# A change to a kernel

A Trainium2 kernel in Tile. Each change is traced through the code before it is run; then its result is given, and at the end why.

## The inputs

From the reference program:

~~~python
D_MODEL = 2048
BATCH = 1
SEQ = 256
DEPTH = 1
LRU_W = D_MODEL // 2
LRU_BLOCKS = 8
LRU_BW = LRU_W // LRU_BLOCKS
CONV_W = 4
LRU_C = 8.0
ATT_DV = 128
ATT_DQK = ATT_DV // 2
ATT_HEADS = (D_MODEL - LRU_W) // ATT_DV
ATT_QK = 2 * ATT_HEADS * ATT_DQK
ATT_V = ATT_HEADS * ATT_DV
MIX_W = LRU_W + ATT_V
IN_W = 2 * LRU_W + 2 * ATT_QK + ATT_V
Q_BLOCK = 128
REL_BUCKETS = 32
REL_MAX_DIST = 128
FFN_HIDDEN = int(math.ceil(8 * D_MODEL / 3 / 256)) * 256
PLE_DIM = 256
LN_EPS = 1e-5
ALPHA = (2 * DEPTH) ** 0.25
BETA = (8 * DEPTH) ** -0.25
kernel_name = "hymba_rglru_diffattn_deepnorm_ple"
_first_inputs = setup_inputs
_narrow_inputs = setup_inputs
~~~

The reference program's inputs, by name, type and shape:

~~~text
x: float32 [1, 256, 2048]
p: float32 [1, 1, 256, 256]
w_in: float32 [1, 2048, 5120]
conv_w: float32 [1, 4, 1024]
conv_b: float32 [1, 1024]
lru_wa: float32 [1, 8, 128, 128]
lru_ba: float32 [1, 8, 128]
lru_wx: float32 [1, 8, 128, 128]
lru_bx: float32 [1, 8, 128]
lru_lambda: float32 [1, 1024]
diff_lq1: float32 [1, 64]
diff_lk1: float32 [1, 64]
diff_lq2: float32 [1, 64]
diff_lk2: float32 [1, 64]
diff_subln_g: float32 [1, 128]
rel_bias: float32 [32, 8]
w_out: float32 [1, 2048, 2048]
ln1_g: float32 [1, 2048]
ln1_b: float32 [1, 2048]
w_ffn_gate: float32 [1, 2048, 5632]
w_ffn_up: float32 [1, 2048, 5632]
w_ffn_down: float32 [1, 5632, 2048]
ln2_g: float32 [1, 2048]
ln2_b: float32 [1, 2048]
w_ple_gate: float32 [1, 2048, 2048]
b_ple_gate: float32 [1, 2048]
w_ple_proj: float32 [1, 256, 2048]
ln3_g: float32 [1, 2048]
ln3_b: float32 [1, 2048]
~~~

## The kernel

This version passes the check below.

~~~python
import math
from contextlib import ExitStack
import numpy as np
import concourse.bass as bass
import concourse.tile as tile
from concourse import mybir
from concourse._compat import with_exitstack
from concourse.masks import make_identity
F32 = mybir.dt.float32
F32R = mybir.dt.float32r
BF16 = mybir.dt.bfloat16
AF = mybir.ActivationFunctionType
ALU = mybir.AluOpType
AX = mybir.AxisListType
PSUM = bass.MemoryType.PSUM
DRAM = bass.MemoryType.DRAM
P = 128
D = 2048
S = 256
KT = D // P
NB = 8
H = 8
FH = 5632
FT = FH // P
PLE = 256
EPS = 1e-5
ALPHA = 2 ** 0.25
LAM_INIT = 0.8 - 0.6 * math.exp(0.0)
SUB_SCALE = 1.0 - LAM_INIT
NBUCKET = 32
MAXDIST = 128
NEG = -1e37
FPARTS = ((0, 16), (16, 16), (32, 12))
RW = 384
WARM = 8
XCHUNKS = ((0, 1), (1, 1), (2, 2), (4, 2), (6, 2), (8, 2), (10, 2), (12, 2), (14, 2))
FIRST = 3
BUFS = 3
NORM1 = ("H s0 H", "u00 u01", "z00", "z01 H", "t01 t00 s1 x02", "l00", "v10 l01 x11 H u10 t02",
         "y02 z10 H", "u03 v01 t11 z03 L L l02 t03", "v11 u13 l03 z13 L", "t10 y11 v12 v00", "u12 z12",
         "l10 t12 l11 v13 L t13 l12", "L H l13 v03", "v02 L", "H", "P", "r02 r11 E")
NORM2 = ("s0 H", "", "u00 x01 z00 H", "t00 L t01 u02", "y01 x03 l00 H z02", "t02", "s1 l01",
         "L x10 L l02 H L", "x12 u11 t10", "y10 z11 l10", "t12 t11", "l11 y12 H u13 z13",
         "l12 t03 y03 r10", "H P", "l03 L t13 l13", "r01", "L r12 r03")
NSM = 32 + 8 * 4 + 1 + 64
PAIRS = KT // 2
SEVEN = 2
class Stream:
    def __init__(self, nc, pool, srcs, after_load, sevens):
        self.nc, self.pool, self.srcs, self.after_load = nc, pool, srcs, after_load
        self.sevens = sevens
        self.order = [(n, j) for n in range(len(srcs)) for j in range(4 if n in sevens else 2)]
        self.place = {key: i for i, key in enumerate(self.order)}
        self.sums, self.sums_pool = {}, None
        self.loaded = self.released = self.his = self.los = 0
        self.freed = self.seen = 0
        self.w32, self.parts, self.jobs, self.spare = {}, {}, [], []
        self.unit = 0
        self.held = False
    def split(self, hi, lo, src):
        self.nc.scalar.copy(hi, src)
        self.nc.vector.tensor_tensor(lo, src, hi.bitcast(F32), ALU.subtract)
    def new_load(self, w=None):
        w = w if w is not None else self.pool.tile([P, 2048], F32, tag="w32", name="w32", bufs=BUFS)
        self.w32[self.loaded] = w
        self.loaded += 1
        return w
    def new_half(self):
        i = self.his
        if len(self.order) - i <= len(self.spare):
            wh, wl = self.spare[len(self.order) - i - 1]
        else:
            wh = self.pool.tile([P, 1024], F32R, tag="wh", name="wh", bufs=2 * BUFS)
            wl = self.pool.tile([P, 1024], F32R, tag="wl", name="wl", bufs=2 * BUFS)
        self.parts[self.order[i]] = wh, wl
        self.his += 1
        return wh, wl
    def load(self):
        while self.loaded < min(max(self.released, FIRST) + BUFS, len(self.srcs)):
            n = self.loaded
            w = self.new_load()
            if isinstance(self.srcs[n], tuple):
                for i, src in enumerate(self.srcs[n]):
                    dst = w[:, i * 1024:(i + 1) * 1024].rearrange("p (f c) -> p f c", f=4)
                    self.nc.sync.dma_start(dst, src)
            else:
                for c in (slice(0, 1024), slice(1024, 2048)) if n == FIRST else (slice(0, 2048),):
                    self.nc.sync.dma_start(w[:, c], self.srcs[n][:, c])
            if n in self.after_load:
                self.after_load[n]()
    def blocks(self, n):
        return self.w32[n].rearrange("p (g f k c) -> p g f k c", g=2, f=4, k=2)
    def source(self, i):
        n, j = self.order[i]
        if n in self.sevens and j:
            if j == 1:
                return self.blocks(n)[:, 1, :, 1, :], 512
            return self.sums[n][:, (j - 2) * 1024:(j - 1) * 1024], 1024
        return self.w32[n][:, j * 1024:j * 1024 + 1024], 1024
    def shaped(self, t, src, cols):
        return t[:, :cols].rearrange("p (f c) -> p f c", f=4) if cols == 512 else t
    def add_up(self, n, j):
        add = lambda out, a, b: self.nc.vector.tensor_tensor(out, a, b, ALU.add)
        b = self.blocks(n)
        if j == 0:
            self.sums[n] = self.sums_pool.tile([P, 2048], F32, tag="T", name="sums", bufs=2)
        t = self.sums[n].rearrange("p (i f c) -> p i f c", i=4, f=4)
        if j == 0:
            w = self.w32[n]
            diagonal = bass.AP(w.tensor, w.offset, [w.ap[0], [1024 + P, 2], [2 * P, 4], [1, P]])
            add(t[:, 0:2], diagonal, b[:, 1, :, 0, :].unsqueeze(1).broadcast_to([P, 2, 4, P]))
        else:
            t1, t2, t4 = t[:, 0], t[:, 2], t[:, 3]
            add(t2, t1, b[:, 1, :, 1, :])
            add(t4, t2, b[:, 0, :, 1, :])
    def prepare_lo(self):
        n, j = self.order[self.los]
        wh, wl = self.parts[n, j]
        src, cols = self.source(self.los)
        wh, wl = (self.shaped(t, src, cols) for t in (wh, wl))
        self.nc.vector.tensor_tensor(wl, src, wh.bitcast(F32), ALU.subtract)
        self.released += j == 1
        self.los += 1
        self.load()
    def prepare_hi(self):
        n, j = self.order[self.his]
        src, cols = self.source(self.his)
        wh, wl = self.new_half()
        self.nc.scalar.copy(self.shaped(wh, src, cols), src)
        if n in self.sevens and j < 2:
            self.add_up(n, j)
    def room(self):
        spare = len(self.spare) if len(self.order) - self.his <= len(self.spare) else 0
        return self.his < min(self.seen + 2 * BUFS + spare, len(self.order)) and self.order[self.his][0] < self.loaded
    def prepare(self):
        if self.los < self.his:
            self.prepare_lo()
        self.load()
        if self.room():
            self.prepare_hi()
    def tick(self, prepare=True):
        for job in list(self.jobs):
            job[0] -= 1
            if job[0] <= 0:
                try:
                    job[0] = next(job[1]) or 1
                except StopIteration:
                    self.jobs.remove(job)
        if prepare and not self.held:
            self.prepare()
        self.seen = self.freed
    def start(self, job, wait=1):
        self.jobs.append([wait, job])
    def half(self, n, j):
        i = self.place[n, j]
        while i >= 2 * FIRST and self.los <= i:
            self.prepare()
        return self.parts[n, j]
    def free(self, n=1):
        self.freed += n
    def take(self, n=1):
        self.unit += n
        return self.unit - n
@with_exitstack
def tile_hybrid_layer(ctx: ExitStack, tc: tile.TileContext, t: dict):
    nc = tc.nc
    const = ctx.enter_context(tc.tile_pool(name="const", bufs=1))
    dram = ctx.enter_context(tc.tile_pool(name="dram", bufs=1, space=DRAM))
    wp = ctx.enter_context(tc.tile_pool(name="wp", bufs=1))
    act = ctx.enter_context(tc.tile_pool(name="act", bufs=1))
    pm = ctx.enter_context(tc.tile_pool(name="pm", bufs=4, space=PSUM))
    pa = ctx.enter_context(tc.tile_pool(name="pa", bufs=1, space=PSUM))
    OUT01 = [(blk, kq) for kq in (0, 2, 1, 3) for blk in range(2)]
    srcs = [t["w_a"][b] for b in range(NB)]
    srcs += [t["w_v"][blk, kq] for blk in range(2) for kq in range(4)]
    for h in range(H):
        srcs += [t["w_a"][i + h] for i in (16, 24, 8)]
    srcs += [t["w_out"][blk, kq] for blk, kq in OUT01]
    srcs += [t["w_out"][blk, kq] for blk in (2, 3) for kq in range(4)]
    srcs += [t["w_pp"][u] for u in range(2)]
    sevens = set()
    for f0, nf in FPARTS:
        for f in range(f0, f0 + nf, 4):
            sevens.update(range(len(srcs) + PAIRS - SEVEN, len(srcs) + PAIRS))
            srcs += [tuple(t[w][f:f + 4, :, 2 * P * j:2 * P * (j + 1)].rearrange("f p c -> p f c")
                           for w in ("w_gate", "w_up")) for j in range(PAIRS)]
        srcs += [t["w_down"][f0 // 4 + kq, blk] for blk in range(4) for kq in range(nf // 4)]
    srcs += [t["w_pg"][blk, kq] for blk in range(4) for kq in range(4)]
    after_load = {}
    st = Stream(nc, wp, srcs, after_load, sevens)
    def bank(name):
        return pm.tile([P, 512], F32, tag="mm", name=name)
    def aux(name):
        return pa.tile([P, 512], F32, tag="aux", name=name, bufs=2)
    def feature_rows(ps, n, xhl, k0, k1):
        for k in range(k0, k1):
            wh, wl = st.half(n, k // 8)
            c = slice((k % 8) * P, (k % 8 + 1) * P)
            nc.tensor.matmul(ps, wh[:, c], xhl[:, k, :], start=(k == 0), stop=False)
            nc.tensor.matmul(ps[:, :S], wl[:, c], xhl[:, k, :S], start=False, stop=(k == KT - 1))
    def feature_major(xhl, name, units=1):
        n = st.take(units)
        pss = [bank(name) for _ in range(units)]
        for q in range(4):
            for u, ps in enumerate(pss):
                feature_rows(ps, n + u, xhl, 4 * q, 4 * q + 4)
                st.free(q % 2)
                st.tick()
        return pss if units > 1 else pss[0]
    def gather(out, ps):
        nc.scalar.copy(out, ps[:, S:])
        yield
        nc.vector.tensor_tensor(out, ps[:, :S], out, ALU.add)
    def token_rows(ps, n, ahl, i, k, h, first, last, cols=slice(0, 512)):
        wh, wl = st.half(n, i // 2)
        c = slice((i % 2) * 512 + cols.start, (i % 2) * 512 + cols.stop)
        ah = ahl[:, k, h * P:(h + 1) * P]
        al = ahl[:, k, S + h * P:S + (h + 1) * P]
        nc.tensor.matmul(ps, ah, wh[:, c], start=first, stop=False)
        nc.tensor.matmul(ps, ah, wl[:, c], start=False, stop=False)
        nc.tensor.matmul(ps, al, wh[:, c], start=False, stop=last)
    def token_major(ps, ahl, kq, first, last):
        n = st.take()
        for i in range(4):
            for h in range(2):
                token_rows(ps[h], n, ahl, i, 4 * kq + i, h, first and i == 0, last and i == 3)
            st.free(i % 2)
            st.tick()
    def token_halves(ps, ahl, kqs, first, last, then=None):
        n = st.take(len(kqs))
        for h in range(2):
            for u, kq in enumerate(kqs):
                for i in range(4):
                    f = first and u == 0 and i == 0
                    e = last and u == len(kqs) - 1 and i == 3
                    token_rows(ps[h], n + u, ahl, i, 4 * kq + i, h, f, e)
                    if i % 2:
                        st.free(h)
                        st.tick()
            if h == 0 and then is not None:
                next(then)
                st.start(then)
    mixer = ExitStack()
    mx = mixer.enter_context(tc.tile_pool(name="mx", bufs=1))
    zero = const.tile([P, 512], BF16, name="zero")
    nc.vector.memset(zero, 0.0)
    wps = bank("wps")
    for i in range(WARM):
        nc.tensor.matmul(wps, zero[:, :P], zero, start=True, stop=True)
    small = const.tile([P, NSM], F32, name="small")
    lq = const.tile([P, 4, 64], F32, name="lq")
    oh = mx.tile([NBUCKET, RW], F32, tag="sc", name="oh", bufs=2)
    rb = mx.tile([NBUCKET, H], F32, name="rb")
    conv_w = small[:, 0:32].rearrange("p (b t) -> p b t", t=4)
    conv_b, lru_ba, lru_bx, lru_lam = (small[:, 32 + 8 * i:40 + 8 * i] for i in range(4))
    ln_cols = {n: small[:, 33 + 32 * n:65 + 32 * n].rearrange("p (a k) -> p a k", k=KT) for n in (1, 2)}
    ident = const.tile([P, P], F32, name="ident")
    make_identity(nc, ident)
    neghalf = const.tile([P, 2], F32, name="neghalf")
    nc.gpsimd.memset(neghalf, -0.5)
    tiny = const.tile([P, 1], F32, name="tiny")
    nc.gpsimd.memset(tiny, 2.0 ** -100)
    xhl = act.tile([P, KT, 2 * S], F32R, tag="B", name="xhl")
    xs = [mx.tile([P, 8, S], F32, tag=g, name="xs") for g in ("xc", "ga")]
    wg = []
    def load_gates():
        wg.append(mx.tile([P, NB, 2 * P], F32, tag="bt", name="wg"))
        nc.sync.dma_start(wg[0], t["lru_w"])
    def load_small():
        nc.sync.dma_start(small, t["small"])
        nc.sync.dma_start(lq, t["lqk"].partition_broadcast(P))
        nc.sync.dma_start(oh, t["onehot"])
        nc.sync.dma_start(rb, t["rel_bias"])
    after_load[FIRST] = load_small
    after_load[FIRST + 2] = load_gates
    w0 = act.tile([P, FIRST, 2048], F32, tag="A", name="w0")
    w32 = [st.new_load(w0[:, u, :]) for u in range(FIRST)]
    parts = [[st.new_half() for _ in range(2)] for _ in range(FIRST)]
    x8 = [xs[k0 // 8][:, k0 % 8:k0 % 8 + n, :] for k0, n in XCHUNKS]
    for (k0, n), x in zip(XCHUNKS, x8):
        c = slice(k0 * P, (k0 + n) * P)
        nc.sync.dma_start(x, t["xT"][:, k0:k0 + n, :])
        nc.sync.dma_start(w0[:, :, c], t["w_a"][0:FIRST, :, c].rearrange("u p c -> p u c"))
    st.load()
    first = [bank("xr") for _ in range(FIRST)]
    n0 = st.take(FIRST)
    for (k0, n), x in zip(XCHUNKS, x8):
        ks = slice(k0, k0 + n)
        st.split(xhl[:, ks, :S], xhl[:, ks, S:], x)
        for u in range(FIRST):
            c = slice(k0 * P, (k0 + n) * P)
            cw = slice((k0 % 8) * P, (k0 % 8 + n) * P)
            wh, wl = parts[u][k0 // 8]
            st.split(wh[:, cw], wl[:, cw], w32[u][:, c])
        for u, ps in enumerate(first):
            feature_rows(ps, n0 + u, xhl, k0, k0 + n)
            if (k0 + n) % 8 == 0:
                st.free()
            if k0 + n > 8:
                st.tick(prepare=False)
    st.los = 2 * FIRST
    st.released = FIRST
    g08 = const.tile([P, 1], F32, name="g08")
    sp = const.tile([P, 8, NB], F32, name="sp")
    sp4, spm8 = sp[:, 5, :], sp[:, 6, :]
    lt = const.tile([P, 2, 64], F32, name="lt")
    ls = const.tile([P, 4], F32, name="ls")
    neglam = ls[:, 3:4]
    def small_values():
        e, s, s2, pz, q = (sp[:, i, :] for i in range(5))
        nc.scalar.activation(e, lru_lam, AF.Abs)
        nc.scalar.activation(e, e, AF.Exp, scale=-1.0)
        nc.vector.tensor_tensor(lt, lq[:, 0:2, :], lq[:, 2:4, :], ALU.mult)
        nc.vector.reduce_sum(ls[:, 0:2], lt, AX.X)
        nc.scalar.activation(ls[:, 0:2], ls[:, 0:2], AF.Exp)
        yield
        nc.vector.tensor_scalar(g08, small[:, 64:65], SUB_SCALE, None, ALU.mult)
        nc.vector.tensor_tensor(ls[:, 2:3], ls[:, 1:2], ls[:, 0:1], ALU.subtract)
        nc.vector.tensor_scalar(neglam, ls[:, 2:3], LAM_INIT, None, ALU.subtract)
        nc.vector.tensor_scalar(s, e, 2.0, None, ALU.add)
        nc.vector.reciprocal(s, s)
        yield
        nc.vector.tensor_tensor(s, s, e, ALU.mult)
        nc.vector.tensor_tensor(s2, s, s, ALU.mult)
        nc.vector.tensor_scalar(pz, s2, 1.0 / 17, None, ALU.mult)
        for d in (15, 13, 11, 9, 7, 5, 3):
            if d in (13, 9, 5):
                yield
            nc.vector.scalar_tensor_tensor(pz, pz, 1.0 / d, s2, ALU.add, ALU.mult)
        yield
        nc.vector.scalar_tensor_tensor(pz, pz, 1.0, s, ALU.add, ALU.mult)
        nc.vector.tensor_scalar(q, lru_lam, -1.0, 0.0, ALU.mult, ALU.max)
        nc.vector.scalar_tensor_tensor(q, pz, 2.0, q, ALU.mult, ALU.add)
        yield
        nc.vector.tensor_scalar(sp4, q, 4.0, None, ALU.mult)
        nc.vector.tensor_scalar(spm8, q, -8.0, None, ALU.mult)
    st.start(small_values(), 2)
    rv = mx.tile([H, RW], F32, tag="sc", name="rv", bufs=2)
    rd = dram.tile([H, P, RW], F32, name="rd")
    rd1 = dram.tile([H, RW], F32, name="rd1")
    def relative_bias():
        rps = aux("rps")
        nc.tensor.matmul(rps[:H, :RW], rb, oh, start=True, stop=True)
        yield
        nc.vector.tensor_copy(rv[:, :S], rps[:H, :S])
        nc.vector.memset(rv[:, S:], NEG)
        nc.gpsimd.dma_start(rd1, rv)
        nc.gpsimd.dma_start(rd, rd1.unsqueeze(1).broadcast_to([H, P, RW]))
    xc = mx.tile([P, NB, S], F32, tag="xc", name="xc")
    ga = mx.tile([P, NB, S], F32, tag="ga", name="ga")
    th = mx.tile([P, NB, S], F32, name="th")
    def lru_gates():
        whl = act.tile([P, 2, NB, 2 * P], F32R, tag="A", name="whl")
        for b in range(NB):
            x, y = th[:, b, :], xc[:, b, :]
            nc.scalar.activation(y, x, AF.Identity, bias=conv_b[:, b:b + 1], scale=conv_w[:, b, 3:4])
            for i in range(1, 4):
                yield
                nc.vector.scalar_tensor_tensor(y[:, i:], x[:, :S - i], conv_w[:, b, 3 - i:4 - i], y[:, i:],
                                               ALU.mult, ALU.add)
            yield
            yhl = mx.tile([P, 2, S], F32R, tag="yhl", name="yhl", bufs=2)
            nc.scalar.copy(yhl[:, 0, :], y)
            nc.scalar.copy(whl[:, 0, b, :], wg[0][:, b, :])
            yield
            nc.vector.tensor_tensor(yhl[:, 1, :], y, yhl[:, 0, :].bitcast(F32), ALU.subtract)
            nc.vector.tensor_tensor(whl[:, 1, b, :], wg[0][:, b, :], whl[:, 0, b, :].bitcast(F32), ALU.subtract)
            st.start(lru_gate(b, y, yhl, whl[:, :, b, :]), 5)
    def lru_gate(b, y, yhl, whl):
        gp = aux("gp").rearrange("p (a b) -> p a b", a=2)
        for i in range(2):
            c = slice(i * P, (i + 1) * P)
            nc.tensor.matmul(gp[:, i, :], whl[:, 0, c], yhl[:, 0, :], start=True, stop=False)
            nc.tensor.matmul(gp[:, i, :], whl[:, 1, c], yhl[:, 0, :], start=False, stop=False)
            nc.tensor.matmul(gp[:, i, :], whl[:, 0, c], yhl[:, 1, :], start=False, stop=True)
        yield
        g = ga[:, b, :]
        gx = mx.tile([P, S], F32, tag="gl", name="gx", bufs=2)
        nc.scalar.activation(g, gp[:, 0, :], AF.Sigmoid, bias=lru_ba[:, b:b + 1])
        nc.scalar.activation(gx, gp[:, 1, :], AF.Sigmoid, bias=lru_bx[:, b:b + 1])
        nc.scalar.activation(th[:, b, :], g, AF.Tanh, scale=sp4[:, b:b + 1])
        yield
        nc.vector.tensor_tensor(y, y, gx, ALU.mult)
        if b == NB - 1:
            st.start(recurrence())
    def recurrence():
        for i in range(2):
            c = slice(i * 4, i * 4 + 4)
            nc.scalar.activation(th[:, c, :], th[:, c, :], AF.Sqrt, bias=tiny[:, 0:1])
            yield
        for b in range(NB + 3):
            if b < NB:
                nc.scalar.activation(ga[:, b, :], ga[:, b, :], AF.Exp, scale=spm8[:, b:b + 1])
            if 0 < b <= NB:
                c = b - 1
                nc.vector.scalar_tensor_tensor(th[:, c, :], ga[:, c, :], 1.0, th[:, c, :], ALU.add, ALU.mult)
            if 1 < b <= NB + 1:
                c = b - 2
                nc.vector.tensor_tensor(th[:, c, :], th[:, c, :], xc[:, c, :], ALU.mult)
            if 2 < b:
                c = b - 3
                nc.vector.tensor_tensor_scan(xc[:, c, :], ga[:, c, :], th[:, c, :], 0.0, ALU.mult, ALU.add)
            yield 2
    for b in range(FIRST):
        st.start(gather(th[:, b, :], first[b]), 1 + b)
    st.start(lru_gates(), 8)
    for b in range(FIRST, NB):
        st.start(gather(th[:, b, :], feature_major(xhl, "xr")))
    v = mx.tile([P, 2, H * P], F32, name="v")
    def keep_values(blk, ps):
        for h in range(2):
            nc.scalar.copy(v[:, h, blk * 512:(blk + 1) * 512], ps[h])
            yield
    bt = None
    for blk in range(2):
        ps = [bank("vps") for _ in range(2)]
        for kq in range(4):
            token_major(ps, xhl, kq, kq == 0, kq == 3)
            if blk == 0 and kq == 0:
                st.start(relative_bias())
            if blk == 1 and kq == 0:
                bt = mx.tile([P, H, S], F32, tag="bt", name="bt")
                nc.gpsimd.dma_start(bt, bass.AP(rd.tensor, 127, [[RW - 1, P], [P * RW, H], [1, S]]))
        st.start(keep_values(blk, ps))
    mhl = act.tile([P, KT, 2 * S], F32R, tag="A", name="mhl")
    def lru_out(b, ps):
        yg = mx.tile([P, S], F32, tag="yg", name="yg", bufs=2)
        yield from gather(yg, ps)
        yield
        g = mx.tile([P, S], F32, tag="gl", name="gl", bufs=2)
        nc.scalar.activation(g, yg, AF.Square)
        yield
        nc.vector.tensor_scalar(g, g, 0.044715, 1.0, ALU.mult, ALU.add)
        nc.vector.tensor_tensor(g, g, yg, ALU.mult)
        yield
        nc.scalar.activation(g, g, AF.Tanh, scale=math.sqrt(2.0 / math.pi))
        yield
        nc.vector.scalar_tensor_tensor(g, g, 1.0, yg, ALU.add, ALU.mult)
        nc.vector.scalar_tensor_tensor(g, xc[:, b, :], 0.5, g, ALU.mult, ALU.mult)
        yield
        nc.scalar.copy(mhl[:, b, :S], g)
        yield
        nc.vector.tensor_tensor(mhl[:, b, S:], g, mhl[:, b, :S].bitcast(F32), ALU.subtract)
    SEG = ((0, 0, P), (1, P, S))
    khl = mx.tile([P, 2, 2, S], F32R, name="khl")
    for j in range(2):
        r = slice(64 - j * 64, 128 - j * 64)
        for i in range(2):
            nc.vector.tensor_copy(khl[r, i, j, :], zero[r, :S])
    def attention(h, qps, kps):
        qT = mx.tile([P, S], F32, tag="qT", name="qT")
        qhl = mx.tile([P, 2, S], F32R, tag="yhl", name="qhl", bufs=2)
        yield from gather(qT, qps)
        yield
        nc.scalar.copy(qhl[:, 0, :], qT)
        yield
        nc.vector.tensor_tensor(qhl[:, 1, :], qT, qhl[:, 0, :].bitcast(F32), ALU.subtract)
        yield
        kT = mx.tile([P, S], F32, tag="kT", name="kT")
        yield from gather(kT, kps())
        yield
        ds = [slice(j * 64, (j + 1) * 64) for j in range(2)]
        for j, r in enumerate(ds):
            nc.scalar.copy(khl[r, 0, j, :], kT[r, :])
        yield
        for j, r in enumerate(ds):
            nc.vector.tensor_tensor(khl[r, 1, j, :], kT[r, :], khl[r, 0, j, :].bitcast(F32), ALU.subtract)
        yield 2
        sps = pa.tile([P, 2, 512], F32, tag="sc", name="sps")
        for i, n in enumerate((P, S)):
            out = sps[:, i, :2 * n].rearrange("p (a b) -> p a b", a=2)
            qh, ql = (qhl[:, a, i * P:(i + 1) * P] for a in range(2))
            kh, kl = (khl[:, a, :, :n] for a in range(2))
            nc.tensor.matmul(out, qh, kh, start=True, stop=False)
            nc.tensor.matmul(out, qh, kl, start=False, stop=False)
            nc.tensor.matmul(out, ql, kh, start=False, stop=True)
        yield
        sc = mx.tile([P, 2, P + S], F32, tag="sc", name="sc", bufs=2)
        sm = mx.tile([P, 3, 4], F32, tag="st", name="sm", bufs=2)
        for i, o, n in SEG:
            nc.vector.scalar_tensor_tensor(
                sc[:, :, o:o + n], sps[:, i, :2 * n].rearrange("p (a b) -> p a b", a=2), 0.125,
                bt[:, h, S - n:].unsqueeze(1).broadcast_to([P, 2, n]), ALU.mult, ALU.add)
            nc.vector.tensor_reduce(sm[:, 0, 2 * i:2 * i + 2], sc[:, :, o:o + n], AX.X, ALU.max, negate=True)
            yield
        for i, o, n in SEG:
            for j in range(2):
                c = 2 * i + j
                nc.scalar.activation(sc[:, j, o:o + n], sc[:, j, o:o + n], AF.Exp,
                                     bias=sm[:, 0, c:c + 1], accum_out=sm[:, 1, c:c + 1])
            yield
        nc.vector.reciprocal(sm[:, 2, :], sm[:, 1, :])
        at = mx.tile([P, P + S], F32, tag="at", name="at", bufs=2)
        for i, o, n in SEG:
            c = 2 * i
            nc.vector.tensor_scalar(sc[:, 1, o:o + n], sc[:, 1, o:o + n], sm[:, 2, c + 1:c + 2], neglam,
                                    ALU.mult, ALU.mult)
            nc.vector.scalar_tensor_tensor(at[:, o:o + n], sc[:, 0, o:o + n], sm[:, 2, c:c + 1],
                                           sc[:, 1, o:o + n], ALU.mult, ALU.add)
        yield 3
        tps = aux("tps")
        for i in range(3):
            nc.tensor.transpose(tps[:, i * P:(i + 1) * P], at[:, i * P:(i + 1) * P], ident)
        yield
        aT = mx.tile([P, 3, P], F32, tag="aT", name="aT")
        nc.scalar.copy(aT, tps[:, :3 * P].rearrange("p (a b) -> p a b", b=P))
        yield 2
        ops = aux("ops")
        hc = slice(h * P, (h + 1) * P)
        nc.tensor.matmul(ops[:, 0:P], aT[:, 0, :], v[:, 0, hc], start=True, stop=True)
        nc.tensor.matmul(ops[:, P:S], aT[:, 1, :], v[:, 0, hc], start=True, stop=False)
        nc.tensor.matmul(ops[:, P:S], aT[:, 2, :], v[:, 1, hc], start=False, stop=True)
        yield
        o = mx.tile([P, 2, P], F32, tag="o", name="o", bufs=2)
        rs = mx.tile([P, 2], F32, tag="rs", name="rs", bufs=2)
        for i in range(2):
            nc.scalar.activation(o[:, i, :], ops[:, i * P:(i + 1) * P], AF.Square, accum_out=rs[:, i:i + 1])
        nc.gpsimd.tensor_scalar(rs, rs, 1.0 / P, EPS, ALU.mult, ALU.add)
        nc.gpsimd.tensor_tensor(rs, rs, neghalf, ALU.pow)
        yield 2
        for i in range(2):
            nc.vector.tensor_scalar(o[:, i, :], ops[:, i * P:(i + 1) * P], rs[:, i:i + 1], None, ALU.mult)
        yield 2
        ups = aux("ups")
        for i in range(2):
            nc.tensor.transpose(ups[:, i * P:(i + 1) * P], o[:, i, :], ident)
        yield
        hi = mhl[:, NB + h, :S]
        nc.scalar.activation(hi, ups[:, :S], AF.Copy, scale=g08[:, 0:1])
        yield
        nc.vector.scalar_tensor_tensor(mhl[:, NB + h, S:], ups[:, :S], g08[:, 0:1], hi.bitcast(F32),
                                       ALU.mult, ALU.subtract)
    for h in range(H):
        qps = feature_major(xhl, "q")
        kps = []
        st.start(attention(h, qps, lambda kps=kps: kps[0]))
        kps.append(feature_major(xhl, "k"))
        ps = feature_major(xhl, "yg")
        st.start(lru_out(h, ps))
    out01 = [[bank("ops") for _ in range(2)] for _ in range(2)]
    for blk, kq in OUT01[:-2]:
        token_major(out01[blk], mhl, kq, kq == 0, False)
    assert not st.jobs
    mixer.close()
    late = ctx.enter_context(tc.tile_pool(name="late", bufs=1))
    z = late.tile([P, 2, D], F32, name="z")
    for i in range(4):
        c = slice(i * 512, (i + 1) * 512)
        nc.gpsimd.dma_start(z[:, :, c], t["x"][:, :, c])
    def load_gb(n):
        gb = late.tile([P, 2, D], F32, tag="gb", name="gb")
        nc.gpsimd.dma_start(gb[:, 0, :], t[f"ln{n}_g"].partition_broadcast(P))
        nc.gpsimd.dma_start(gb[:, 1, :], t[f"ln{n}_b"].partition_broadcast(P))
        return gb[:, 0, :], gb[:, 1, :]
    def tmp(name):
        return late.tile([P, 512], F32, tag="tmp", name=name, bufs=7)
    def new_stats():
        return late.tile([P, 2, 5, 6], F32, tag="stats", name="stats", bufs=2)
    def norm_scale(stats, h, n=4):
        mv = late.tile([P, 5], F32, tag="mv", name="mv", bufs=2)
        nc.vector.bn_aggr(mv[:, 0:2], stats[:, h, 0:n])
        nc.gpsimd.tensor_scalar(mv[:, 2:3], mv[:, 1:2], 1.0, EPS, ALU.mult, ALU.add)
        nc.gpsimd.tensor_tensor(mv[:, 3:4], mv[:, 2:3], neghalf[:, 0:1], ALU.pow)
        nc.gpsimd.tensor_scalar(mv[:, 4:5], mv[:, 0:1], mv[:, 3:4], -1.0, ALU.mult, ALU.mult)
        return mv[:, 0:1], mv[:, 3:4], mv[:, 4:5]
    def norm_apply(h, blks, mv, gb):
        mu, rstd, _ = mv
        us = []
        for blk in blks:
            c = slice(blk * 512, (blk + 1) * 512)
            us.append(tmp("u"))
            nc.vector.scalar_tensor_tensor(us[-1], z[:, h, c], mu, gb[0][:, c], ALU.subtract, ALU.mult)
        for blk, u in zip(blks, us):
            c = slice(blk * 512, (blk + 1) * 512)
            nc.vector.scalar_tensor_tensor(z[:, h, c], u, rstd, gb[1][:, c], ALU.mult, ALU.add)
    def residual(h, blk, ps, scale, stats=None):
        c = slice(blk * 512, (blk + 1) * 512)
        if scale:
            nc.vector.scalar_tensor_tensor(z[:, h, c], z[:, h, c], ALPHA, ps, ALU.mult, ALU.add)
        else:
            nc.vector.tensor_tensor(z[:, h, c], z[:, h, c], ps, ALU.add)
        if stats is not None:
            nc.vector.bn_stats(stats[:, h, blk, :], z[:, h, c])
    def residuals(blk, ps, scale, stats=None):
        for h in range(2):
            residual(h, blk, ps[h], scale, stats)
            yield
    def norm_to(script, xhl, pss, scale, stats, gb, cols, then=None):
        mvs, us, tps = {}, {}, {}
        st.held = True
        def step(what, h, b):
            mu, rstd, nmr = mvs.get(h, (None, None, None))
            c = slice(b * 512, (b + 1) * 512)
            ks = slice(b * 4, b * 4 + 4)
            hi, lo = (xhl[:, ks, i + h * P:i + h * P + P] for i in (0, S))
            if what == "s":
                residual(h, 3, pss[h], scale, stats)
                mvs[h] = norm_scale(stats, h)
            elif what == "u":
                us[h, b] = tmp("u")
                nc.vector.scalar_tensor_tensor(us[h, b], z[:, h, c], mu, gb[0][:, c], ALU.subtract, ALU.mult)
            elif what == "z":
                nc.vector.scalar_tensor_tensor(z[:, h, c], us[h, b], rstd, gb[1][:, c], ALU.mult, ALU.add)
            elif what == "x":
                nc.scalar.activation(z[:, h, c], z[:, h, c], AF.Identity, bias=nmr, scale=rstd)
                us[h, b] = None
            elif what == "t":
                tp = aux("tp")
                for i in range(4):
                    k = b * 4 + i
                    nc.tensor.transpose(tp[:, i * P:(i + 1) * P], z[:, h, k * P:(k + 1) * P], ident)
                tps[h, b] = tp.rearrange("p (a b) -> p a b", b=P)
                if us[h, b] is not None:
                    nc.scalar.copy(hi, tps[h, b])
            elif what == "y":
                y = tmp("y").rearrange("p (a b) -> p a b", b=P)
                for i, k in enumerate(range(b * 4, b * 4 + 4)):
                    nc.scalar.activation(y[:, i, :], tps[h, b][:, i, :], AF.Identity,
                                         bias=cols[:, 1, k:k + 1], scale=cols[:, 0, k:k + 1])
                tps[h, b] = y
                nc.scalar.copy(hi, y)
            elif what == "l":
                nc.vector.tensor_tensor(lo, tps[h, b], hi.bitcast(F32), ALU.subtract)
            elif what == "v":
                nc.scalar.copy(ev[h][:, c], inputs[b][h])
            elif what == "r":
                nc.vector.tensor_tensor(z[:, h, c], z[:, h, c], gb[0][:, c], ALU.mult)
                nc.vector.tensor_tensor(z[:, h, c], z[:, h, c], gb[1][:, c], ALU.add)
        for tick in script:
            for a in tick.split():
                if a == "H":
                    st.prepare_hi()
                elif a == "L":
                    st.prepare_lo()
                elif a == "P":
                    st.held = False
                elif a == "E":
                    for h in range(2):
                        nc.gpsimd.dma_start(evd[h], ev[h])
                else:
                    step(a[0], int(a[1]), int(a[2:] or 0))
            yield
        st.held = False
        if then is not None:
            yield from then()
    gb = load_gb(1)
    stats = new_stats()
    for blk, kq in OUT01[-2:]:
        token_major(out01[blk], mhl, kq, False, True)
        st.start(residuals(blk, out01[blk], True, stats))
    phl = late.tile([P, 2, 2 * S], F32R, name="phl")
    p32 = tmp("p32").rearrange("p (a b) -> p a b", b=S)
    nc.gpsimd.dma_start(p32, t["pT"])
    ev = [late.tile([P, D], F32, tag="T", name="ev", bufs=2) for _ in range(2)]
    evd = dram.tile([2, P, D], F32, name="evd")
    st.sums_pool = late
    ps = [bank("ops") for _ in range(2)]
    for kq in range(4):
        token_major(ps, mhl, kq, kq == 0, kq == 3)
    st.start(residuals(2, ps, True, stats))
    st.split(phl[:, :, :S], phl[:, :, S:], p32)
    inputs = []
    def ple_unit():
        n = st.take()
        for j in range(2):
            if j == 0:
                ps = [bank("eps") for _ in range(2)]
            else:
                both = pa.tile([P, 2, 512], F32, tag="sc", name="eps")
                ps = [both[:, h, :] for h in range(2)]
            inputs.append(ps)
            for k in range(2):
                for h in range(2):
                    token_rows(ps[h], n, phl, 2 * j + k, k, h, k == 0, k == 1)
                st.free(k)
                st.tick()
    x1 = act.tile([P, KT, 2 * S], F32R, tag="B", name="x1")
    xsum = []
    def sums_of_x1():
        xsum.append(late.tile([P, SEVEN, 4, 2, P], F32R, tag="gb", name="xsum"))
        work = act.tile([P, 2 * SEVEN * 512], F32, tag="A", name="work")
        x, sums = work[:, :SEVEN * 512], work[:, SEVEN * 512:]
        ks = slice(KT - 2 * SEVEN, KT)
        nc.vector.tensor_tensor(x.rearrange("p (k s) -> p k s", s=S), x1[:, ks, :S].bitcast(F32),
                                x1[:, ks, S:].bitcast(F32), ALU.add)
        yield
        a11, a21, a12, a22 = (x.rearrange("p (m i c) -> p m i c", i=4, c=P)[:, :, i, :] for i in range(4))
        s1, s3, s2, s4 = (sums.rearrange("p (m i c) -> p m i c", i=4, c=P)[:, :, i, :] for i in range(4))
        nc.vector.tensor_tensor(s1, a22, a21, ALU.subtract)
        nc.vector.tensor_tensor(s3, a11, a21, ALU.subtract)
        yield
        nc.vector.scalar_tensor_tensor(s2, s1, -1.0, a11, ALU.mult, ALU.subtract)
        nc.vector.tensor_tensor(s4, a12, s2, ALU.add)
        yield
        sums = sums.rearrange("p (n c) -> p n c", c=P)
        hi, lo = (xsum[0].rearrange("p m i a c -> p (m i) a c")[:, :, a, :] for a in range(2))
        nc.scalar.copy(hi, sums)
        yield
        nc.vector.tensor_tensor(lo, sums, hi.bitcast(F32), ALU.subtract)
    ps = [bank("ops") for _ in range(2)]
    for kq in range(2):
        token_major(ps, mhl, kq, kq == 0, False)
    token_halves(ps, mhl, (2, 3), False, True, norm_to(NORM1, x1, ps, True, stats, gb, ln_cols[1], sums_of_x1))
    for u in range(2):
        ple_unit()
    stats = new_stats()
    def product(ps, a, w, first, last):
        out = ps.rearrange("p (f c) -> p f c", c=P)
        nc.tensor.matmul(out, a[0], w[0], start=first, stop=False)
        nc.tensor.matmul(out, a[0], w[1], start=False, stop=False)
        nc.tensor.matmul(out, a[1], w[0], start=False, stop=last)
    def operand(n, j, i):
        parts = st.half(n, j)
        if n in st.sevens and j:
            return [w[:, i * 512:(i + 1) * 512].rearrange("p (f c) -> p f c", c=P) for w in parts]
        return [w.rearrange("p (f k c) -> p f k c", f=4, k=2)[:, :, i, :] for w in parts]
    def gate_up(hT, i0):
        n0 = st.take(PAIRS)
        q = [[bank("gu") for _ in range(2)] for _ in range(2)]
        for m in range(PAIRS - SEVEN):
            for g in range(2):
                for h in range(2):
                    for i in range(2):
                        k = 2 * m + i
                        a = [x1[:, k, o + h * P:o + (h + 1) * P] for o in (0, S)]
                        product(q[h][g], a, operand(n0 + m, g, i), m + i == 0,
                                g * h * i == 1 and m == PAIRS - SEVEN - 1)
                    st.free(h)
                    st.tick()
        pp = [aux("p1"), aux("p6")]
        both = pa.tile([P, 2, 512], F32, tag="sc", name="p57")
        p1, p6, p5, p7 = pp[0], pp[1], both[:, 0, :], both[:, 1, :]
        for m in range(PAIRS - SEVEN, PAIRS):
            n, first, last = n0 + m, m == PAIRS - SEVEN, m == PAIRS - 1
            def x(h, i):
                return [x1[:, 2 * m + i, o + h * P:o + (h + 1) * P] for o in (0, S)]
            def sx(i):
                return [xsum[0][:, m - PAIRS + SEVEN, i, a, :] for a in range(2)]
            product(q[0][0], x(0, 1), operand(n, 0, 1), False, last)
            product(p1, x(0, 0), operand(n, 0, 0), first, last)
            if last:
                if hT is None:
                    hT = act.tile([P, KT, 2 * S], F32R, tag="A", name="hT")
                st.start(finish(hT, i0, q, p1, p6, p5, p7))
            st.free()
            st.tick()
            product(q[0][1], sx(3), operand(n, 1, 0), False, last)
            st.free()
            product(p5, sx(0), operand(n, 2, 0), first, last)
            st.tick()
            product(p7, sx(1), operand(n, 2, 1), first, last)
            st.free()
            product(q[1][0], x(1, 1), operand(n, 3, 1), False, last)
            st.tick()
            product(p6, sx(2), operand(n, 3, 0), first, last)
            st.free()
            st.tick()
        return hT
    def finish(hT, i0, q, p1, p6, p5, p7):
        add = lambda out, a, b, op=ALU.add: nc.vector.tensor_tensor(out, a, b, op)
        yield
        g0 = tmp("g0")
        nc.scalar.copy(g0, q[0][0])
        yield
        u0 = tmp("u0")
        nc.scalar.copy(u0, q[0][1])
        add(g0, p1, g0)
        u1 = tmp("u1")
        nc.scalar.copy(u1, q[1][1])
        yield
        g1, u2, u3 = tmp("g1"), tmp("u2"), tmp("u3")
        nc.scalar.copy(g1, q[1][0])
        nc.scalar.copy(u2, p6)
        nc.scalar.activation(g0, g0, AF.Silu)
        yield
        add(u2, p1, u2)
        add(u3, p7, u2)
        add(u2, p5, u2)
        yield
        add(g1, g1, u3)
        add(u3, p5, u3)
        add(u0, u0, u2, ALU.subtract)
        nc.scalar.activation(g1, g1, AF.Silu)
        yield
        add(u1, u1, u3, ALU.subtract)
        add(g0, g0, u0, ALU.mult)
        yield
        add(g1, g1, u1, ALU.mult)
        for h, g in enumerate((g0, g1)):
            tp = aux("tp")
            for i in range(4):
                nc.tensor.transpose(tp[:, i * P:(i + 1) * P], g[:, i * P:(i + 1) * P], ident)
            yield
            tp = tp.rearrange("p (a b) -> p a b", b=P)
            hi, lo = (hT[:, i0:i0 + 4, o + h * P:o + (h + 1) * P] for o in (0, S))
            nc.scalar.copy(hi, tp)
            yield
            nc.vector.tensor_tensor(lo, tp, hi.bitcast(F32), ALU.subtract)
    for part, (f0, nf) in enumerate(FPARTS):
        hT = None
        for i0 in range(0, nf, 4):
            hT = gate_up(hT, i0)
        nq = nf // 4
        end = part == len(FPARTS) - 1
        if end:
            gb = load_gb(2)
        for blk in range(4):
            ps = [bank("dps") for _ in range(2)]
            if end and blk == 3:
                x2 = act.tile([P, KT, 2 * S], F32R, tag="B", name="x2")
                token_major(ps, hT, 0, True, False)
                token_halves(ps, hT, (1, 2), False, True, norm_to(NORM2, x2, ps, False, stats, gb, ln_cols[2]))
                continue
            for kq in range(nq):
                token_major(ps, hT, kq, kq == 0, kq == nq - 1)
            st.start(residuals(blk, ps, part == 0, stats if end else None))
    ev = [late.tile([P, D], F32, tag="T", name="ev", bufs=2) for _ in range(2)]
    for h in range(2):
        nc.gpsimd.dma_start(ev[h], evd[h])
    stats3 = new_stats()
    spare = act.tile([P, 2, 2, 1024], F32R, tag="A", name="spare")
    st.spare = [(spare[:, j, 0, :], spare[:, j, 1, :]) for j in range(2)]
    def load_pb(blk):
        pb = tmp("pb")
        nc.gpsimd.dma_start(pb, t["b_ple"][blk * 512:(blk + 1) * 512].partition_broadcast(P))
        return pb
    def gated(h, blk, ps, pb, cols=slice(0, 512), stat=None):
        c = slice(blk * 512 + cols.start, blk * 512 + cols.stop)
        n = cols.stop - cols.start
        g = tmp("pg")[:, :n]
        nc.vector.tensor_tensor(g, ps[:, :n], pb[:, cols], ALU.add)
        nc.scalar.activation(g, g, AF.Sigmoid)
        yield
        nc.vector.tensor_tensor(g, g, ev[h][:, c], ALU.mult)
        nc.vector.scalar_tensor_tensor(z[:, h, c], z[:, h, c], ALPHA, g, ALU.mult, ALU.add)
        nc.vector.bn_stats(stats3[:, h, blk if stat is None else stat, :], z[:, h, c])
    def both_gated(blk, ps, pb):
        for h in range(2):
            yield from gated(h, blk, ps[h], pb)
    pb = load_pb(0)
    ps = [bank("gps") for _ in range(2)]
    token_halves(ps, x2, (0, 1, 2), True, False)
    gb3 = load_gb(3)
    token_major(ps, x2, 3, False, True)
    st.start(both_gated(0, ps, pb))
    for blk in range(1, 3):
        pb = load_pb(blk)
        ps = [bank("gps") for _ in range(2)]
        for kq in range(4):
            token_major(ps, x2, kq, kq == 0, kq == 3)
        st.start(both_gated(blk, ps, pb))
    pb = load_pb(3)
    ps0 = bank("gps")
    ps1 = [bank("ps1"), aux("ps1")]
    n = st.take(4)
    def last_rows(u, h, i, p=None):
        if h == 0:
            token_rows(ps0, n + u, x2, i, 4 * u + i, 0, u + i == 0, u * 4 + i == 15)
        else:
            token_rows(ps1[p][:, :S], n + u, x2, i, 4 * u + i, 1, u + i == 0, u * 4 + i == 15,
                       slice(p * S, (p + 1) * S))
    def store(h, blk):
        c = slice(blk * 512, (blk + 1) * 512)
        nc.sync.dma_start(t["out"][h * P:(h + 1) * P, c], z[:, h, c])
    def finish_first():
        yield from gated(0, 3, ps0, pb)
        mv = norm_scale(stats3, 0)
        for blk in (0, 2):
            yield
            norm_apply(0, (blk, blk + 1), mv, gb3)
            store(0, blk)
            store(0, blk + 1)
    for u in range(4):
        for i in range(4):
            last_rows(u, 0, i)
            if i % 2:
                st.tick()
    st.start(finish_first())
    for p in range(2):
        for u in range(4):
            for i in range(4):
                last_rows(u, 1, i, p)
            st.tick()
        st.start(gated(1, 3, ps1[p], pb, slice(p * S, (p + 1) * S), 3 + p))
    while st.jobs:
        st.tick()
    mv = norm_scale(stats3, 1, 5)
    for blk in (0, 2):
        norm_apply(1, (blk, blk + 1), mv, gb3)
        store(1, blk)
        store(1, blk + 1)
def _buckets():
    half = NBUCKET // 2
    b = []
    for n in range(S):
        if n < half:
            b.append(n)
        else:
            big = half + int(math.log(n / half) / math.log(MAXDIST / half) * (NBUCKET - half) + 1e-9)
            b.append(min(big, NBUCKET - 1))
    return b
def _onehot():
    oh = np.zeros((NBUCKET, RW), np.float32)
    for n, b in enumerate(_buckets()):
        oh[b, 255 - n] = 1.0
    return oh
def _stationary(w):
    f = w.shape[1] // P
    return w.reshape(KT, P, f, P).transpose(2, 1, 0, 3).reshape(f, P, KT * P)
def _moving(w):
    r, c = w.shape[0] // 512, w.shape[1] // 512
    return w.reshape(r, 4, P, c, 512).transpose(3, 0, 2, 1, 4).reshape(c, r, P, 2048)
def _channels(a):
    a = a.reshape(-1, NB, P)
    return a.transpose(2, 1, 0).reshape(P, -1)
def _layout(i):
    f = {k: np.asarray(v) for k, v in i.items()}
    x = f["x"][0]
    w_in = f["w_in"][0]
    a = {}
    a["xT"] = x.T.reshape(KT, P, S).transpose(1, 0, 2)
    a["x"] = x.reshape(2, P, D).transpose(1, 0, 2)
    a["pT"] = f["p"][0, 0].T.reshape(2, P, S).transpose(1, 0, 2)
    a["w_a"] = _stationary(w_in[:, :4096])
    a["w_v"] = _moving(w_in[:, 4096:])
    a["w_out"] = _moving(f["w_out"][0])
    a["w_gate"] = _stationary(f["w_ffn_gate"][0])
    a["w_up"] = _stationary(f["w_ffn_up"][0])
    a["w_down"] = _moving(f["w_ffn_down"][0]).transpose(1, 0, 2, 3)
    a["w_pg"] = _moving(f["w_ple_gate"][0])
    a["w_pp"] = f["w_ple_proj"][0].reshape(2, P, 2, 2, 512).transpose(2, 1, 3, 0, 4).reshape(2, P, 2048)
    a["small"] = np.concatenate(
        [_channels(f["conv_w"][0]), _channels(f["conv_b"][0]), f["lru_ba"][0].T, f["lru_bx"][0].T,
         _channels(f["lru_lambda"][0]), f["diff_subln_g"][0][:, None]]
        + [f[n][0].reshape(KT, P).T for n in ("ln1_g", "ln1_b", "ln2_g", "ln2_b")], axis=1)
    a["lru_w"] = np.concatenate([f["lru_wa"][0], f["lru_wx"][0]], axis=2).transpose(1, 0, 2)
    a["lqk"] = np.stack([f["diff_lq1"][0], f["diff_lq2"][0], f["diff_lk1"][0], f["diff_lk2"][0]])
    a["onehot"] = _onehot()
    a["rel_bias"] = f["rel_bias"]
    for n in (1, 2, 3):
        a[f"ln{n}_g"] = f[f"ln{n}_g"][0]
        a[f"ln{n}_b"] = f[f"ln{n}_b"][0]
    a["b_ple"] = f["b_ple_gate"][0]
    return {k: np.ascontiguousarray(v) for k, v in a.items()}
def kernel(**inputs):
    import concourse.bacc as _bacc
    from concourse.bass_utils import run_bass_kernel_spmd as _run
    nc = _bacc.Bacc("TRN2", target_bir_lowering=False, num_devices=1)
    arrays = {f"in_{k}": v for k, v in _layout(inputs).items()}
    t = {k[3:]: nc.dram_tensor(k, v.shape, mybir.dt.from_np(v.dtype), kind="ExternalInput").ap()
         for k, v in arrays.items()}
    t["out"] = nc.dram_tensor("out_h", (S, D), F32, kind="ExternalOutput").ap()
    with tile.TileContext(nc) as tc:
        with tc.manual_schedule():
            tile_hybrid_layer(tc, t)
    r = _run(nc, [arrays], core_ids=[0])
    return r.results[0]["out_h"].reshape(1, S, D)
~~~

## The check

Each version is built for the chip and then run in the instruction-level simulator with its race detector on. The run must end, and the outputs must be finite and agree with the reference within bounds. A version can fail by a data race, a semaphore race, a deadlock, NaN or inf, wrong values, a read of memory that it has not written, or a refusal by the build. The simulator fills memory that was never written with NaN and refuses most reads of bytes that still belong to an earlier tile. Tile gives a tile its slot at its first write; tiles of one tag take their slots in the order in which the code first writes them, while other ready work may be reordered; a deadlock over slots is found when the kernel is built. The race detector takes semaphore waits and drains, with what follows from them, as order. Queue order serves between TensorE's matmuls and transposes, except in the row-tile case below; on another engine it does not order a compute instruction's write after an earlier compute instruction's read, whatever the distance. It also counts as data races, when nothing orders them, two engines on one PSUM bank and 32-partition quadrant, reads included; two matmuls from different row tiles of one tiling mode into one bank and quadrant; and two Pool instructions in which different Q7 cores both read or both write the same 16 partitions, the cores being counted from each operand's start partition. A wait on an engine's compute instruction covers its earlier compute instructions. Most reads of SBUF or PSUM bytes last written under another tensor's name are refused, padding included.

## Change 1, to the kernel above

~~~diff
--- before.py
+++ after.py
@@ -184,7 +184,8 @@
             sevens.update(range(len(srcs) + PAIRS - SEVEN, len(srcs) + PAIRS))
             srcs += [tuple(t[w][f:f + 4, :, 2 * P * j:2 * P * (j + 1)].rearrange("f p c -> p f c")
                            for w in ("w_gate", "w_up")) for j in range(PAIRS)]
-        srcs += [t["w_down"][f0 // 4 + kq, blk] for blk in range(4) for kq in range(nf // 4)]
+        srcs += [t["w_down"][f0 // 4 + kq, blk] for kq in range(nf // 4) for blk in range(2)]
+        srcs += [t["w_down"][f0 // 4 + kq, blk] for blk in range(2, 4) for kq in range(nf // 4)]
     srcs += [t["w_pg"][blk, kq] for blk in range(4) for kq in range(4)]
     after_load = {}
     st = Stream(nc, wp, srcs, after_load, sevens)
@@ -762,30 +763,35 @@
         g0 = tmp("g0")
         nc.scalar.copy(g0, q[0][0])
         yield
-        u0 = tmp("u0")
+        u0, u1 = tmp("u0"), tmp("u1")
         nc.scalar.copy(u0, q[0][1])
         add(g0, p1, g0)
-        u1 = tmp("u1")
         nc.scalar.copy(u1, q[1][1])
         yield
         g1, u2, u3 = tmp("g1"), tmp("u2"), tmp("u3")
         nc.scalar.copy(g1, q[1][0])
         nc.scalar.copy(u2, p6)
+        yield
+        add(u2, p1, u2)
         nc.scalar.activation(g0, g0, AF.Silu)
         yield
-        add(u2, p1, u2)
         add(u3, p7, u2)
+        yield
         add(u2, p5, u2)
         yield
         add(g1, g1, u3)
+        yield
         add(u3, p5, u3)
+        nc.scalar.activation(g1, g1, AF.Silu)
+        yield
         add(u0, u0, u2, ALU.subtract)
-        nc.scalar.activation(g1, g1, AF.Silu)
         yield
         add(u1, u1, u3, ALU.subtract)
+        yield
         add(g0, g0, u0, ALU.mult)
         yield
         add(g1, g1, u1, ALU.mult)
+        yield 4
         for h, g in enumerate((g0, g1)):
             tp = aux("tp")
             for i in range(4):
@@ -794,7 +800,7 @@
             tp = tp.rearrange("p (a b) -> p a b", b=P)
             hi, lo = (hT[:, i0:i0 + 4, o + h * P:o + (h + 1) * P] for o in (0, S))
             nc.scalar.copy(hi, tp)
-            yield
+            yield 2
             nc.vector.tensor_tensor(lo, tp, hi.bitcast(F32), ALU.subtract)
     for part, (f0, nf) in enumerate(FPARTS):
         hT = None
@@ -804,7 +810,14 @@
         end = part == len(FPARTS) - 1
         if end:
             gb = load_gb(2)
+        two = [[bank("dps") for _ in range(2)] for _ in range(2)]
+        for kq in range(nq):
+            for blk in range(2):
+                token_major(two[blk], hT, kq, kq == 0, kq == nq - 1)
         for blk in range(4):
+            if blk < 2:
+                st.start(residuals(blk, two[blk], part == 0, stats if end else None), 1 + 2 * blk)
+                continue
             ps = [bank("dps") for _ in range(2)]
             if end and blk == 3:
                 x2 = act.tile([P, KT, 2 * S], F32R, tag="B", name="x2")
~~~

### Trace

**Step 1. The hunks.**
- Hunk 1: the `w_down` load order becomes kq-outer for blk 0 and 1, and kq-inner for blk 2 and 3. It touches `srcs` and the `w32` slots.
- Hunk 2: `finish` gains yields before its transposes, including `yield 4`. `u1` is now named three lines earlier. It touches tag `tmp` (7 slots), tag `aux` (2 PSUM slots), tag `sc` (1 slot) and the `mm` banks.
- Hunk 3: `yield` becomes `yield 2` before the low half of `hT` is written.
- Hunk 4: `two` takes four `mm` banks, and `token_major` runs kq-outer over blk 0 and 1. Their residuals start with waits 1 and 3.

**Step 2. Does the load order match its use?** `st.take()` numbers units in call order. The new loop calls `token_major(two[blk], hT, kq, ...)` for kq 0 with blk 0 and 1, then kq 1, and so on. The first list is `for kq in range(nf // 4) for blk in range(2)`, which is the same sequence. The remaining list is blk 2 with every kq, then blk 3, and the loop below consumes it that way. The count stays 4·nq. The orders agree.

**Step 3. Ticks of `finish`.** A job started with wait 1 runs at the next `st.tick()`. `finish` starts in m = 7, before that m's first tick, so four ticks fall inside its own `gate_up`.
- Tick 1: nothing.
- Tick 2: copy of q[0][0].
- Tick 3: copies of q[0][1] and q[1][1], and `add(g0, p1, g0)`.
- Tick 4: copies of q[1][0] and p6.
- Tick 5: `add(u2, p1, u2)`. Tick 6: p7. Tick 7: p5 into u2. Tick 8: g1. Tick 9: p5 into u3. Ticks 10 to 13: the rest, ending with `yield 4`.
- Tick 17: `tp` for h = 0 and its transposes. Tick 18: hi. Tick 20: lo, then `tp` for h = 1 and its transposes. Tick 21: hi. Tick 23: lo.

Each accumulator is complete before its read. The last p6 product is issued just before tick 4, and q[1][0] closes before tick 3.

**Step 4. Do the q banks and `sc` stay free for the next group?** The four old q banks have their last reads by tick 4, before the next `gate_up` writes anything. The old p5/p7 tile is last read at tick 9. The new p5 is first written between ticks 9 and 10, since m = 0 takes ticks 5 to 8 and m = 1 has `product(p5, ...)` after its first tick. The order is kept with no slack left over.

**Step 5. Who holds the two `aux` slots at tick 17?** In the next `gate_up`:
- m = 0 covers ticks 5 to 8.
- m = 1 writes the new p1 before tick 9 and the new p6 between ticks 11 and 12.
- The old p1 is last read at tick 5 and the old p6 at tick 4, so the new pair takes both slots.

m = 2 covers ticks 13 to 16. Tick 17 is the first tick of m = 3, and there the old `finish` writes `tp = aux("tp")` by TensorE transposes. The tag has `bufs=2`, and both slots belong to live accumulators. They are written by `product(p1, ...)` and `product(p6, ...)` up to m = 7, and read only by the next `finish`.

The transposes therefore need p1 or p6 released. That release needs the second group's `add(u2, p1, u2)` or `nc.scalar.copy(u2, p6)`, which need the m = 4 to 7 matmuls. Those matmuls are written after the transposes on the same engine, under `with tc.manual_schedule()`. TensorE waits for a release that only its own later matmuls can bring about: a cycle.

**Step 6. Was the same cycle present before the change?** The old `finish` reached its first transposes at tick 8, ahead of the new p1. The order of first writes was tp0, p1, tp1 (tick 10), p6 (before tick 12). tp1 took tp0's slot, and p6 took tp1's after the DVE subtraction. That subtraction depends only on earlier TensorE work, so no cycle existed. The added yields, `yield 4` included, move both transposes behind p1 and p6.

**Step 7. Could reordering rescue it?** If the remaining p1 and p6 matmuls could overtake the transposes, tp0 would wait for the next `finish` to release them, and progress might follow. The name `manual_schedule` suggests that written order holds, but its implementation is not printed. This is the only escape from step 5.

**Step 8. `tmp`.** Old g0 and g1 live to ticks 17 and 20. The next `finish` writes its first temporary after 34 ticks of the old job's count, since one `gate_up` has 32 ticks. In written order the six new temporaries meet at most one other, so seven slots suffice. Naming `u1` earlier changes nothing, because its first write still follows `u0`'s.

**Step 9. Is `hT` written before its reads?** After the last group of a part, four ticks lie in `gate_up`, and each `token_major` has four more.
- Parts 0 and 1: nq = 4, so kq = 3 begins after 4 + 3·2·4 = 28 ticks. Tick 23 is past, so the rows are complete.
- Part 2: nq = 3, so kq = 2 begins after 4 + 16 = 20 ticks. `token_rows` for i = 0, h = 1 reads `hT[:, 8, 128:256]` and its low half. Those are written at ticks 21 and 23, later in program order.

The read precedes its writer in the code, so no dependency makes the read wait for that write. The tile is fresh for this part, so those bytes are unwritten or belong to an earlier tag `A` tile. This is a second fault, found only once execution reaches part 2.

**Step 10. The `dps` banks.** `two` fills four `mm` slots after the q copies. Blk 2 waits for the blk 0 residuals, which are started before it and need only finished matmuls. No cycle arises there.

**Step 11. Weighing.** Two faults stand. The `aux` cycle arises in the second `gate_up` of part 0 and is a slot deadlock, found at the build. The early read of `hT` in part 2 needs a run. The deadlock should be met first. If matmuls were allowed past the transposes, the unwritten read would be the failure instead.

Verdict before the run: it deadlocks (chance of passing: 2 in 100).

### Result

The version read memory that it had not written, or went out of bounds.

~~~text
RuntimeError: Attempt to read data for sbuf tensor hT_7621 (id: 1109) accessed memory that's potentially conflicting with
  - hT_5692 (line 744, id: 804)
~~~

## Trying a fix

Step 9 found this fault: hT_7621 is part 2's tile, and its i0 = 8 rows are read after tick 20 but finished at tick 23. Those bytes still belong to part 1's hT_5692, from the same line 744. `yield 4` supplies exactly the three excess ticks.

~~~diff
--- before.py
+++ after.py
@@ -792,5 +792,5 @@
         yield
         add(g1, g1, u1, ALU.mult)
-        yield 4
+        yield
         for h, g in enumerate((g0, g1)):
             tp = aux("tp")
~~~

The transposes move to ticks 14 and 17, the high halves to 15 and 18, the low halves to 17 and 20. Tick 20 runs before kq = 2 begins, so every row has its writer first, with no tick to spare. Both transposes still follow the new p1 and p6, so the aux slots depend on reordering as before; the build evidently got through that. The shift could still disturb it, which is the main risk. Chance of passing: 83 in 100.

The patched version passed the check.

The run confirms that ending `finish` at tick 20 suffices; the patched version was not run on a chip. The patch cures the fault, giving up three ticks of `yield 4` in all parts. False is the forecast's "Both transposes still follow the new p1 and p6": with `SEVEN = 2`, the new p1 comes after tick 28 and p6 after 31. The aux slots need no reordering, so that "main risk" was unfounded.

## Why change 1 failed

The rule comes from the check: most reads of bytes last written under another tensor's name are refused. A job counted in ticks must therefore issue each write before the code issues the first read that needs it. The unchanged kernel kept this with no tick to spare: its last `lo` came at tick 12, and blk 0 reached kq = 2 after 4 + 8 = 12.

By the code a chip would be harmed: the read precedes its writers in program order, so it takes stale activations (not run).

The trace in hindsight. Step 5 went wrong with "m = 1 writes the new p1 before tick 9". It took `PAIRS - SEVEN` as 1, as if `SEVEN` were 7. The code prints `SEVEN = 2` and `PAIRS = KT // 2` = 8, so m = 0 to 5 are plain and take 24 ticks (5 to 28). The new p1 is first written after tick 28, while the old `tp` is last read at 23, or at 20 in the patched version. No cycle exists in either.

Step 4's "no slack left over" is false as well: the old p5 is last read at tick 9 and the new p5 comes after 29. Step 6's mix of `tp` and p1 in the old kernel is false, since its `finish` ended at tick 12. Its last sentence is false too: with the added yields both transposes still come before the new p1 and p6. Step 7 sought an escape from a cycle that was not there.

Step 9 had the real fault with the right numbers, but step 11 ranked it below the invented deadlock.

To carry over. When a change delays a tick-driven writer or reorders its readers, recompute for every part (here the one with nq = 3 decides) the tick of the last write and of the first read of those rows. Take loop bounds from the printed constants (`SEVEN = 2`), not from what a name suggests.
